# A change to a kernel

A Trainium2 kernel in Tile. Each change is traced through the code before it is run; then its result is given, and at the end why.

## The inputs

From the reference program:

~~~python
D_MODEL = 1024
BATCH = 1
SEQ = 256
DEPTH = 2
GRID_W = 64
CTX_LEN = 256
EPS = 1e-6
MLA_HEADS = 8
Q_LORA = 256
KV_LORA = 128
QK_NOPE = 64
QK_ROPE = 32
V_HEAD = 64
QK_HEAD = QK_NOPE + QK_ROPE
ROPE_BASE = 10000.0
Q_BLOCK = 128
FNET_GROUPS = 4
FNET_GROUP_DIM = 64
FNET_C = FNET_GROUPS * FNET_GROUP_DIM
CONV_C = 256
CONV_W = 31
N_BRANCH = 3
PEER_HEADS = 8
N_KEYS = 128
N_EXPERTS = N_KEYS * N_KEYS
D_KEY = 128
PEER_TOPK = 16
PEER_CHUNK = 128
KV_IN = KV_LORA + QK_ROPE
REST_SPLITS = [Q_LORA, Q_LORA + FNET_C, Q_LORA + FNET_C + 2 * CONV_C]
IN_COLS = KV_IN + Q_LORA + FNET_C + 2 * CONV_C + N_BRANCH * D_MODEL
HEAD_DIM = 64
N_HEADS = D_MODEL // HEAD_DIM
SWA_Q_HEADS = N_HEADS // 2
SWA_KV_HEADS = max(1, SWA_Q_HEADS // 4)
MOBA_HEADS = N_HEADS - SWA_Q_HEADS
SWA_WIDTH = SWA_Q_HEADS * HEAD_DIM
SWA_KV_WIDTH = SWA_KV_HEADS * HEAD_DIM
MOBA_WIDTH = MOBA_HEADS * HEAD_DIM
MIX_WIDTH = SWA_WIDTH + MOBA_WIDTH
SWA_WINDOW = 128
SWA_BLOCK = 128
MOBA_BLOCK = 256
def setup_inputs(seed=0):
    out = dict(first_inputs(seed))
    for name, value in second_inputs(seed + 1).items():
        if name != "x":
            out[name + "_2"] = value
    return out
def setup_inputs(seed=0):
    import zlib
    import numpy as np
    out = dict(_drawn_inputs(seed))
    spreads = {}
    factors = {'ctx': 3.669,
     'g_norm1': 6.839,
     'g_ckv': 8.0,
     'g_cq': 8.0,
     'g_qn': 8.0,
     'g_kn': 8.0,
     'b_dw': 6.181,
     'g_cln': 8.0,
     'b_cln': 8.0,
     'g_norm2': 4.405,
     'ada_b_2': 8.919,
     'mix_b_in_2': 20.298,
     'attn_sinks_2': 18.407,
     'group_gain_2': 22.096,
     'norm_pre_2': 6.517,
     'norm_post_2': 7.055}
    for name, (base, spread) in spreads.items():
        noise = np.random.default_rng([zlib.crc32(name.encode()), seed]).standard_normal(out[name].shape)
        drawn = base * np.exp(spread * noise) if base else spread * noise
        out[name] = __import__('jax').numpy.asarray(drawn.astype(out[name].dtype))
    for name, factor in factors.items():
        out[name] = (out[name] * factor).astype(out[name].dtype)
    return out
~~~

## The kernel

This version passes the check below. Parts that the changes do not touch are left out, as marked.

~~~python
import math
from contextlib import ExitStack
import numpy as np
import concourse.bass as bass
import concourse.bacc as bacc
import concourse.tile as tile
from concourse import mybir
from concourse.bass_utils import run_bass_kernel_spmd
F32 = mybir.dt.float32
F32R = mybir.dt.float32r
U32 = mybir.dt.uint32
I32 = mybir.dt.int32
AF = mybir.ActivationFunctionType
OP = mybir.AluOpType
AX = mybir.AxisListType
PSUM = bass.MemoryType.PSUM
DRAM = bass.MemoryType.DRAM
P = 128
D = 1024
T = 256
L = 2
EPS = 1e-6
NH = 8
QKH = 96
DFF = 2816
NF = DFF // P
NEG = -1e30
LOW = -3.0e38
STAIR = [16 // (i + 1) for i in range(16)]
NCAND = sum(STAIR)
SHIFT = 383
def _layout(parts):
    off, o = {}, 0
    for name, n in parts:
        off[name] = (o, o + n)
        o += n
    return off, o
VOFF, NV = _layout(
# ... lines 39 to 47 left out
COFF, NC = _layout(
# ... lines 49 to 53 left out
NCR = COFF["cs"][0]
def _constants():
    c = np.zeros((P, NC), np.float32)
    def put(name, a):
        a = np.asarray(a, np.float32)
        c[: a.shape[0], COFF[name][0] : COFF[name][0] + a.shape[1]] = a
# ... lines 60 to 65 left out
    col = np.tile(np.arange(64, dtype=np.float32), rows)
# ... lines 67 to 69 left out
    sgn = np.tile(np.concatenate([-np.ones(8), np.ones(8)]), 2)
# ... lines 71 to 74 left out
    cs = np.zeros((P, 2, P))
# ... lines 76 to 80 left out
    at = 2 * np.pi * (np.outer(kt, kt) % T) / T
# ... lines 82 to 92 left out
    return c
def _blocks(w, cols=None):
    k, m = w.shape
    return w.reshape(k // P, P, m // P, P).transpose(2, 1, 0, 3)
def _pieces(w):
    k, m = w.shape
    return np.ascontiguousarray(
        w.reshape(k // P, P, m // P, P).transpose(2, 0, 1, 3).reshape(-1, 8, P, P).transpose(0, 2, 1, 3)
    )
def _col(v):
    return np.asarray(v).reshape(-1, P).T
def prepare(i):
# ... lines 105 to 110 left out
    def put(name, v):
        vecs[:, VOFF[name][0] : VOFF[name][1]] = v
    sel = {}
    q = np.arange(160, 416)
    zf = np.arange(416, 672)
    za, zgt = np.arange(672, 928), np.arange(928, 1184)
    zg = np.arange(1184, 4256)
    wincols = np.concatenate([np.arange(128), q, zf, zgt, za, zg])
    kcol = np.arange(512, 640).reshape(2, 64)
    mixcols = np.concatenate(
        [np.arange(512), kcol[0], kcol[0], kcol[1], kcol[1], np.arange(640, 768), np.arange(768, 1280),
         np.arange(1280, 1792), np.arange(1792, 2304)]
    )
    for l in range(L):
# ... lines 125 to 138 left out
    a["vecs"] = vecs
    def mod(w):
        n = w.shape[1] // 512
        w = w.reshape(2, 4, P, n, 2, T).transpose(3, 4, 0, 2, 1, 5)
        return np.ascontiguousarray(w).reshape(n * 4, P, 8, P)
# ... lines 144 to 174 left out
    a["wmi"] = np.concatenate([_pieces(i["mix_w_in_2"][l][:, mixcols]) for l in range(L)])
    a["wmo"] = np.concatenate([_pieces(i["mix_w_out_2"][l]) for l in range(L)])
    a["gqk"] = np.stack([i["g_qn"], i["g_kn"]], axis=1)
    a["sinks"] = i["attn_sinks_2"]
    a["relb"] = i["rel_bias_2"]
    return {k: np.ascontiguousarray(v) for k, v in a.items()}
def interleave(main, filler, ratio):
    owed = 0.0
    for cost in main:
        owed += cost * ratio
        while owed > 0:
            c = next(filler, None)
            if c is None:
                owed = -1e18
                break
            owed -= c
class Kernel:
    def __init__(self, tc, A, out, ctx, stop=None):
        self.tc, self.nc, self.A, self.out, self.ctx, self.stop = tc, tc.nc, A, out, ctx, stop
        self.n = 0
        self.filler = iter(())
    def fill(self, n):
        for _ in range(n):
            next(self.filler, None)
    def uid(self, s):
        self.n += 1
        return f"{s}_{self.n}"
    def pool(self, name, bufs=1, **k):
        return self.tc.tile_pool(name=name, bufs=bufs, reuse_waits="tile", **k)
    def t(self, pool, shape, tag, dt=F32, bufs=None):
        return pool.tile(shape, dt, name=self.uid(tag), tag=tag, bufs=bufs)
    def ps(self, tag):
        return self.t(self.psum, [P, 512], tag, bufs=self.psb[tag])
    def v(self, name):
        a, b = VOFF[name]
        return self.vecs[:, a:b]
    def c(self, name):
        a, b = COFF[name]
        return self.consts[:, a:b]
    def cload(self, tile_, name, n=1):
        a = COFF[name][0]
        self.nc.sync.dma_start(tile_, self.A["consts"][:, a : a + tile_.shape[1]])
    def setup(self):
        nc, A = self.nc, self.A
        e = self.ctx.enter_context
        self.cp = e(self.pool("cp"))
        self.wp = e(self.pool("wp"))
        self.sm = e(self.pool("sm"))
        self.psum = e(self.pool("psum", space=PSUM))
        self.dram = e(self.pool("dram", space=DRAM))
        self.psb = {"mm": 3, "sc": 2, "tr": 1, "nm": 1, "ad": 1}
        cp = self.cp
        self.consts = self.t(cp, [P, NCR], "consts")
        self.vecs = self.t(cp, [P, NV], "vecs")
        ct = self.t(cp, [P, 8, 3], "ct")
        nc.sync.dma_start(ct, A["ct"])
        nc.sync.dma_start(self.consts, A["consts"][:, 0:NCR])
# ... lines 232 to 239 left out
        nc.scalar.activation(th, ct, AF.Tanh, scale=0.5)
# ... lines 241 to 248 left out
        self.mod1 = [self.t(cp, [P, 48, 2], f"mod1_{l}") for l in range(L)]
        self.mod2 = [self.t(cp, [P, 72, 1], f"mod2_{l}") for l in range(L)]
    def split(self, src, h, l):
        self.nc.scalar.activation(h, src, AF.Copy)
        self.nc.vector.tensor_sub(l, src, h.bitcast(F32))
    def raw(self, ap):
        r = self.t(self.wp, [P, 8, P], "raw", bufs=5)
        self.nc.sync.dma_start(r, ap)
        return r
    def piece(self, ap):
        r = self.raw(ap)
        h = self.t(self.wp, [P, 8, P], "wh", F32R, bufs=2)
        l = self.t(self.wp, [P, 8, P], "wl", F32R, bufs=2)
        self.split(r, h, l)
        return h, l
    def stream(self, name, first):
        state = {}
        def get(blk):
            p = blk // 8
            if state.get("p") != p:
                state["p"], state["t"] = p, self.piece(self.A[name][first + p])
            h, l = state["t"]
            return h[:, blk % 8], l[:, blk % 8]
        return get
    def mm3(self, out, wh, wl, xh, xl, start, stop):
        mm = self.nc.tensor.matmul
        mm(out, wh, xh, start=start, stop=False)
        mm(out, wh, xl, start=False, stop=False)
        mm(out, wl, xh, start=False, stop=stop)
    def linear(self, get, nk, ms, rhs, evac, n=T):
        for m in ms:
            blocks = [get(m * nk + k) if nk != 8 else None for k in range(0)]
            pss = [self.ps("mm") for _ in rhs]
            for k in range(nk):
                wh, wl = get(m * nk + k)
                for ps, (xh, xl) in zip(pss, rhs):
                    self.mm3(ps[:, :n], wh, wl, xh(k), xl(k), k == 0, k == nk - 1)
            evac(m, *[ps[:, :n] for ps in pss])
    def adaln(self, name, first, groups, mod, cpad, bias, ns):
        nc = self.nc
        for g in groups:
            pm = self.ps("ad")
# ... lines 291 to 303 left out
            pt = self.ps("ad")
# ... lines 305 to 317 left out
            yield 1.0
    def gains(self, mod, s, g, gv, tag):
        o = self.t(self.sm, [P, 8], tag)
        self.nc.vector.scalar_tensor_tensor(o, mod[:, 8 * g : 8 * g + 8, s], 1.0, gv, op0=OP.add, op1=OP.mult)
        return o
    def sumsq_begin(self):
        return {"ps": self.ps("nm"), "n": 0}
    def sumsq_add(self, st, ap, last):
        nc = self.nc
        sq = self.t(self.sm, [P, T], "sq", bufs=3)
        nc.scalar.activation(sq, ap, AF.Square)
        nc.tensor.matmul(st["ps"][:, :T], self.ones, sq, start=st["n"] == 0, stop=last)
        st["n"] += 1
    def rstd_of(self, ps, n):
# ... lines 332 to 338 left out
            )
        r = self.t(self.sm, [P, 2], "dgr", bufs=2)
        nc.gpsimd.tensor_tensor(r, dg, self.nhalf[:, 0:2], op=OP.pow)
        dm = self.t(self.sm, [P, 2, P], "dm", bufs=2)
        for i in range(2):
            nc.vector.tensor_scalar(dm[:, i, :], self.ident, r[:, i : i + 1], math.sqrt(n), op0=OP.mult, op1=OP.mult)
        rb = self.ps("nm")
        for i in range(2):
            nc.tensor.matmul(rb[:, i * P : (i + 1) * P], self.ones, dm[:, i, :], start=True, stop=True)
        return rb[:, :T]
    def rms(self, aps, n):
        st = self.sumsq_begin()
        for j, ap in enumerate(aps):
            self.sumsq_add(st, ap, j == len(aps) - 1)
        return self.rstd_of(st["ps"][:, :T], n)
    def scaled_split(self, x, rb, a, sh, h, l):
        nc = self.nc
        u = self.t(self.sm, [P, T], "nu", bufs=3)
        nc.vector.scalar_tensor_tensor(u, x, a, rb, op0=OP.mult, op1=OP.mult)
        if sh is None:
            nc.scalar.activation(h, u, AF.Copy)
            nc.vector.tensor_sub(l, u, h.bitcast(F32))
        else:
            nc.scalar.activation(h, u, AF.Identity, bias=sh)
            nc.vector.scalar_tensor_tensor(l, u, sh, h.bitcast(F32), op0=OP.add, op1=OP.subtract)
    def norm_mod(self, cols, a, sh, h, l):
        x = [self.xt[:, d, cols] for d in range(8)]
        rb = self.rms(x, D)
        for d in range(8):
            self.scaled_split(x[d], rb, a[:, d : d + 1], sh[:, d : d + 1], h(d), l(d))
    def qk_norm(self, pool, t, nh, ssq_extra=None):
        pass
    def rope(self, z, tt, pool, shape3):
        nc = self.nc
        n = shape3
# ... lines 374 to 385 left out
        nc.vector.tensor_tensor(z, z, tmp, op=OP.add)
    def transpose_heads(self, src, dst, rows):
        nc = self.nc
        for h0 in (0, 4):
            pt = self.ps("tr")
            for j in range(4):
                nc.tensor.transpose(pt[:rows, j * P : (j + 1) * P], src[:, h0 + j, :], self.ident)
            src_v = pt[:rows, :].rearrange("p (a b) -> p a b", a=4)
            if h0 == 0:
                nc.scalar.activation(dst(h0), src_v, AF.Copy)
            else:
                nc.vector.tensor_copy(dst(h0), src_v)
    def kv_part(self, l, st):
        nc, mp = self.nc, self.mp
        ckv, krT = st["ckv"], st["krT"]
        wukv = self.t(self.wp, [P, 8, P], "raw", bufs=5).rearrange("p a b -> p (a b)")
        nc.sync.dma_start(wukv, self.A["wukv"][l])
        rb = self.rms([ckv], 128)
        cn = ckv
        nc.vector.scalar_tensor_tensor(cn, ckv, self.v(f"gckv{l}"), rb, op0=OP.mult, op1=OP.mult)
        for tt in range(2):
            tile_i = 2 * st["s"] + tt
            kr = self.t(mp, [P, 1, 32], "kr", bufs=2)
            pt = self.ps("tr")
            nc.tensor.transpose(pt[:, 0:32], krT[:, tt * P : (tt + 1) * P], self.ident[:32, :32])
            nc.scalar.activation(kr[:, 0, :], pt[:, 0:32], AF.Copy)
            ssr = self.t(mp, [P, 2], "ssr", bufs=2)
            j32 = self.t(mp, [P, 32], "j32", bufs=1)
            nc.vector.scalar_tensor_tensor(
                j32, kr[:, 0, :], 1.0, kr[:, 0, :], op0=OP.mult, op1=OP.mult, accum_out=ssr[:, 0:1]
            )
            nc.vector.tensor_tensor(kr[:, 0, :], kr[:, 0, :], self.gqk[:, 1, 64:96], op=OP.mult)
            if st["s"] == 0:
                self.rope(kr, tt, mp, 1)
            kt = self.t(mp, [P, 8, QKH], "kt", bufs=1)
            sq = self.t(mp, [P, 4, T], "w4", bufs=2).rearrange("p a b -> p (a b)")[:, 0:512].rearrange("p (h c) -> p h c", h=8)
            for half in range(2):
                pk = self.ps("sc")
                nc.tensor.matmul(
                    pk, cn[:, tt * P : (tt + 1) * P], wukv[:, half * 512 : half * 512 + 512], start=True, stop=True
                )
                pv = pk.rearrange("p (h c) -> p h c", h=4)
                hh = slice(4 * half, 4 * half + 4)
                nc.scalar.activation(self.vsb[:, tile_i, hh, :], pv[:, :, 64:128], AF.Copy)
                nc.scalar.activation(sq[:, hh, :], pv[:, :, 0:64], AF.Square)
                nc.vector.tensor_copy(kt[:, hh, 0:64], pv[:, :, 0:64])
            ss = self.t(mp, [P, 8], "ss", bufs=2)
            nc.vector.tensor_reduce(ss, sq, axis=AX.X, op=OP.add)
            nc.vector.tensor_scalar(ss, ss, ssr[:, 0:1], 1.0 / QKH, op0=OP.add, op1=OP.mult)
            nc.gpsimd.tensor_scalar(ss, ss, EPS, None, op0=OP.add)
            rk = self.t(mp, [P, 8], "rk", bufs=2)
            nc.gpsimd.tensor_tensor(rk, ss, self.nhalf[:, 0:8], op=OP.pow)
            nc.vector.tensor_tensor(
                kt[:, :, 0:64], kt[:, :, 0:64], rk.unsqueeze(2).to_broadcast([P, 8, 64]), op=OP.mult
            )
            nc.vector.tensor_tensor(
                kt[:, :, 0:64], kt[:, :, 0:64], self.gqk[:, 1, 0:64].unsqueeze(1).to_broadcast([P, 8, 64]), op=OP.mult
            )
            nc.vector.tensor_tensor(
                kt[:, :, 64:96], kr.to_broadcast([P, 8, 32]), rk.unsqueeze(2).to_broadcast([P, 8, 32]), op=OP.mult
            )
            self.transpose_heads(kt, lambda h0: self.kT[:QKH, h0 : h0 + 4, tile_i * P : (tile_i + 1) * P], QKH)
    def q_part(self, l, st):
        nc, mp = self.nc, self.mp
        cq = st["cq"]
        rb = self.rms([cq[:, 0], cq[:, 1]], 256)
# ... lines 452 to 466 left out
                pq = self.ps("sc")
# ... lines 468 to 486 left out
        return qT
    def attention(self, l, st):
        nc, mp = self.nc, self.mp
        qT = self.q_part(l, st)
        kts = [0, 1, 2, 3] if st["s"] == 0 else [2, 3]
        nk = len(kts) * P
        k0 = kts[0] * P
        scale = QKH ** -0.5
        aoh = self.t(mp, [P, 4, T], "aoh", F32R, bufs=1)
        aol = self.t(mp, [P, 4, T], "aol", F32R, bufs=1)
        st["ao"] = (aoh, aol)
        yield 6.0
        for hp in range(4):
            po = self.ps("nm")
            for h in (2 * hp, 2 * hp + 1):
                o0 = 64 * (h % 2)
                for qt in range(2):
                    sc = self.ps("sc")
                    nc.tensor.matmul(
                        sc[:, :nk], qT[:QKH, h, qt * P : (qt + 1) * P], self.kT[:QKH, h, k0 : k0 + nk], start=True, stop=True
                    )
                    p = self.softmax(mp, sc[:, :nk], nk, scale)
                    pt = self.ps("tr")
                    for j in range(len(kts)):
                        nc.tensor.transpose(pt[:, j * P : (j + 1) * P], p[:, j * P : (j + 1) * P], self.ident)
                    pT = self.t(mp, [P, 4, P], "pT", bufs=2)
                    nc.scalar.activation(pT.rearrange("p a b -> p (a b)")[:, :nk], pt[:, :nk], AF.Copy)
                    for j, kt in enumerate(kts):
                        nc.tensor.matmul(
                            po[o0 : o0 + 64, qt * P : (qt + 1) * P], self.vsb[:, kt, h, :], pT[:, j, :],
                            start=j == 0, stop=j == len(kts) - 1,
                        )
                    yield 2.0
            nc.scalar.activation(aoh[:, hp], po[:, :T], AF.Copy)
            nc.vector.tensor_sub(aol[:, hp], po[:, :T], aoh[:, hp].bitcast(F32))
    def softmax(self, pool, sc, nk, scale):
        nc = self.nc
        mx = self.t(self.sm, [P, 4], "mx", bufs=4)
        nc.vector.reduce_max(mx[:, 0:1], sc, axis=AX.X)
        nc.vector.tensor_scalar(mx[:, 1:2], mx[:, 0:1], -scale, None, op0=OP.mult)
        p = self.t(pool, [P, 512], "p", bufs=2)
        nc.scalar.activation(p[:, :nk], sc, AF.Exp, bias=mx[:, 1:2], scale=scale, accum_out=mx[:, 2:3])
        nc.vector.reciprocal(mx[:, 3:4], mx[:, 2:3])
        nc.vector.tensor_scalar(p[:, :nk], p[:, :nk], mx[:, 3:4], None, op0=OP.mult)
        return p
    def fnet(self, l, st):
        nc, mp = self.nc, self.mp
        zf = st["zf"]
        cs = self.t(mp, [P, T], "cs", bufs=1)
        self.cload(cs, "cs")
        ctn = self.t(mp, [P, 4, T], "w4", bufs=2)
        self.cload(ctn.rearrange("p a b -> p (a b)"), "ct")
        ab = self.t(mp, [P, 4, T], "w4", bufs=2).rearrange("p (a b) c -> p a b c", a=2)
        for cc in range(2):
            for tt in range(2):
                pz = self.ps("sc")
                nc.tensor.matmul(pz[:, :T], zf[:, cc, tt * P : (tt + 1) * P], cs, start=True, stop=True)
                nc.scalar.activation(ab[:, tt, cc, :], pz[:, :T], AF.Copy)
        fh = self.t(mp, [P, 2, T], "fh", F32R, bufs=1)
        fl = self.t(mp, [P, 2, T], "fl", F32R, bufs=1)
        st["f"] = (fh, fl)
        for cc in range(2):
            pf = self.ps("sc")
            for tt in range(2):
                for j in range(2):
                    nc.tensor.matmul(
                        pf[:, :T], ab[:, tt, cc, j * P : (j + 1) * P], ctn[:, 2 * j + tt, :],
                        start=tt == 0 and j == 0, stop=tt == 1 and j == 1,
                    )
            nc.scalar.activation(fh[:, cc], pf[:, :T], AF.Copy)
            nc.vector.tensor_sub(fl[:, cc], pf[:, :T], fh[:, cc].bitcast(F32))
        yield 8.0
    def conv(self, l, st):
        nc, mp = self.nc, self.mp
        u = st["u"]
        w = self.v(f"wdw{l}")
        acc = self.t(mp, [P, 4, T], "w4", bufs=2)[:, 0:2]
        for cc in range(2):
            nc.vector.tensor_scalar(
                acc[:, cc], u[:, cc, 0:T], w[:, cc * 31 : cc * 31 + 1], self.v(f"bdw{l}")[:, cc : cc + 1],
                op0=OP.mult, op1=OP.add,
            )
        for k in range(1, 31):
            for cc in range(2):
                nc.vector.scalar_tensor_tensor(
                    acc[:, cc], u[:, cc, k : k + T], w[:, cc * 31 + k : cc * 31 + k + 1], acc[:, cc],
                    op0=OP.mult, op1=OP.add,
                )
            yield 0.7
        pm = self.ps("nm")
        for cc in range(2):
            nc.tensor.matmul(pm[:, :T], self.ones, acc[:, cc], start=cc == 0, stop=cc == 1)
        for cc in range(2):
            nc.vector.scalar_tensor_tensor(
                acc[:, cc], pm[:, :T], -1.0 / 256, acc[:, cc], op0=OP.mult, op1=OP.add
            )
        rb = self.rms([acc[:, 0], acc[:, 1]], 256)
        vh = self.t(mp, [P, 2, T], "vh", F32R, bufs=1)
        vl = self.t(mp, [P, 2, T], "vl", F32R, bufs=1)
        st["v"] = (vh, vl)
        for cc in range(2):
            g, b = self.v(f"gcln{l}")[:, cc : cc + 1], self.v(f"bcln{l}")[:, cc : cc + 1]
            y = self.t(self.sm, [P, T], "nu", bufs=3)
            nc.vector.scalar_tensor_tensor(y, acc[:, cc], g, rb, op0=OP.mult, op1=OP.mult)
            nc.vector.tensor_scalar(y, y, b, None, op0=OP.add)
            th = self.t(self.sm, [P, T], "sq", bufs=3)
            nc.scalar.activation(th, y, AF.Tanh, scale=0.5)
            nc.vector.scalar_tensor_tensor(y, th, 1.0, y, op0=OP.add, op1=OP.mult)
            nc.scalar.activation(vh[:, cc], y, AF.Copy, scale=0.5)
            nc.vector.scalar_tensor_tensor(
                vl[:, cc], y, 0.5, vh[:, cc].bitcast(F32), op0=OP.mult, op1=OP.subtract
            )
        yield 4.0
    def mixer(self, l):
        nc = self.nc
        with ExitStack() as es:
            mp = self.mp = es.enter_context(self.pool(f"mp{l}"))
            self.gqk = self.t(mp, [P, 2, QKH], "gqk")
            nc.sync.dma_start(
                self.gqk.rearrange("p a b -> p (a b)"), self.A["gqk"][l].rearrange("a b -> (a b)").partition_broadcast(P)
            )
            self.kT = self.t(mp, [P, 8, 512], "kT")
            self.vsb = self.t(mp, [P, 4, 8, 64], "vsb")
            for s in (1, 0):
                self.mixer_stream(l, s)
    def mixer_stream(self, l, s):
        nc, mp = self.nc, self.mp
        st = {"s": s}
        cols = slice(s * T, s * T + T)
        mod = self.mod1[l]
        a = self.gains(mod, s, 1, self.v(f"g1{l}"), f"ga{s}")
        h = self.t(mp, [P, 2, 8, T], "hs", F32R, bufs=2)
        self.norm_mod(cols, a, mod[:, 0:8, s], lambda d: h[:, 0, d], lambda d: h[:, 1, d])
        rhs = (lambda k: h[:, 0, k], lambda k: h[:, 1, k])
        st["ckv"] = self.t(mp, [P, T], "ckv", bufs=1)
        st["krT"] = self.t(mp, [32, T], "krT", bufs=1)
        win = self.stream("win", 33 * l)
        def e0(m, ps):
            nc.scalar.activation(st["ckv"], ps, AF.Copy)
        self.linear(win, 8, [0], [rhs], e0)
        kr = self.t(self.wp, [P, 8, P], "raw", bufs=5)[:, :, 0:32]
        nc.sync.dma_start(kr, self.A["wkr"][l])
        krh = self.t(self.wp, [P, 8, P], "wh", F32R, bufs=2)[:, :, 0:32]
        krl = self.t(self.wp, [P, 8, P], "wl", F32R, bufs=2)[:, :, 0:32]
        self.split(kr, krh, krl)
        pk = self.ps("mm")
        for k in range(8):
            self.mm3(pk[:32, :T], krh[:, k], krl[:, k], rhs[0](k), rhs[1](k), k == 0, k == 7)
        nc.scalar.activation(st["krT"], pk[:32, :T], AF.Copy)
        self.kv_part(l, st)
        if l == 1 and s == 1:
            return
        cq = st["cq"] = self.t(mp, [P, 2, T], "cq", bufs=1)
        zf = st["zf"] = self.t(mp, [P, 2, T], "zf", bufs=1)
        u = st["u"] = self.t(mp, [P, 2, T + 30], "u", bufs=1)
        nc.gpsimd.memset(u[:, :, 0:15], 0.0)
        nc.gpsimd.memset(u[:, :, T + 15 : T + 30], 0.0)
        tg = self.t(mp, [P, 4, T], "w4", bufs=2)[:, 0:2]
        def e1(m, ps):
            j = (m - 1) % 2
            if m < 3:
                nc.scalar.activation(cq[:, j], ps, AF.Copy)
            elif m < 5:
                nc.scalar.activation(zf[:, j], ps, AF.Copy)
            elif m < 7:
                nc.scalar.activation(tg[:, j], ps, AF.Tanh, scale=0.5)
                nc.vector.tensor_scalar(tg[:, j], tg[:, j], 0.5, 0.5, op0=OP.mult, op1=OP.add)
            else:
                nc.vector.tensor_tensor(u[:, j, 15 : 15 + T], ps, tg[:, j], op=OP.mult)
        self.linear(win, 8, range(1, 9), [rhs], e1)
        zg = self.t(mp, [P, 24, T], "zg", bufs=1)
        def e2(m, ps):
            nc.scalar.activation(zg[:, m - 9], ps, AF.Tanh, scale=0.5)
        def zgen():
            for m in range(9, 33):
                self.linear(win, 8, [m], [rhs], e2)
                self.fill(2)
                yield 2.6
        def chain():
            cg = self.conv(l, st)
            yield from self.fnet(l, st)
            for c in self.attention(l, st):
                yield c
                for _ in range(2):
                    yield next(cg, 0.0)
            yield from cg
        z = zgen()
        interleave(chain(), z, 1.0)
        for _ in z:
            pass
        m = self.t(mp, [P, 2, 8, T], "hs", F32R, bufs=2)
        wb = self.stream("wb", 8 * l)
        for d in range(8):
            acc = None
            for b, (act, k0, nk) in enumerate(((st["ao"], 0, 4), (st["f"], 4, 2), (st["v"], 6, 2))):
                ps = self.ps("mm")[:, :T]
                for k in range(nk):
                    wh, wl = wb(d * 8 + k0 + k)
                    self.mm3(ps, wh, wl, act[0][:, k], act[1][:, k], k == 0, k == nk - 1)
                t = self.t(self.sm, [P, T], "nu" if b == 0 else "sq", bufs=3)
                nc.vector.scalar_tensor_tensor(t, zg[:, b * 8 + d], 1.0, ps, op0=OP.add, op1=OP.mult)
                if acc is None:
                    acc = t
                else:
                    nc.vector.tensor_tensor(acc, acc, t, op=OP.add)
            nc.scalar.activation(m[:, 0, d], acc, AF.Copy, scale=0.5)
            nc.vector.scalar_tensor_tensor(
                m[:, 1, d], acc, 0.5, m[:, 0, d].bitcast(F32), op0=OP.mult, op1=OP.subtract
            )
        wo = self.stream("wout", 8 * l)
        def e3(d, ps):
            nc.vector.scalar_tensor_tensor(
                self.xt[:, d, cols], ps, mod[:, 16 + d, s : s + 1], self.xt[:, d, cols], op0=OP.mult, op1=OP.add
            )
        self.linear(wo, 8, range(8), [(lambda k: m[:, 0, k], lambda k: m[:, 1, k])], e3)
    def topk(self, l, tt, tp, qT, sk, gd):
        nc = self.nc
        cols = slice(tt * P, (tt + 1) * P)
        s = self.t(tp, [P, 16, P], "s", bufs=1)
        for hp in range(4):
            ps = self.ps("sc")
            for j in range(2):
                nc.tensor.matmul(
# ... lines 710 to 787 left out
        pt = self.ps("sc")
# ... lines 789 to 799 left out
                pg = self.ps("sc")
# ... lines 801 to 816 left out
    def peer(self, l, budget):
        nc, A = self.nc, self.A
        nt = 512 if l == 0 else T
        ns = nt // T
        mod = self.mod1[l]
        gd = self.t(self.dram, [nt // 32, P, P, 32], f"gd{l}")
        ad = self.t(self.dram, [32, P, 4, nt], f"ad{l}")
        with ExitStack() as es:
            pp = es.enter_context(self.pool(f"pp{l}"))
            h2h = self.t(pp, [P, 8, nt], "h2h", F32R)
            h2l = self.t(pp, [P, 8, nt], "h2l", F32R)
            with self.pool(f"tp{l}") as tp:
                sk = self.t(tp, [P, 8, 256], "sk")
                nc.sync.dma_start(sk, A["sk"][l])
                for s in range(ns):
                    a = self.gains(mod, s, 4, self.v(f"g2{l}"), f"ga{s}")
                    cols = slice(s * T, s * T + T)
                    self.norm_mod(cols, a, mod[:, 24:32, s], lambda d: h2h[:, d, cols], lambda d: h2l[:, d, cols])
                rhs = (lambda k: h2h[:, k], lambda k: h2l[:, k])
                qT = self.t(tp, [P, 8, nt], "qT")
                def eq(m, ps):
                    nc.scalar.activation(qT[:, m], ps, AF.Copy)
                self.linear(self.stream("wqry", 8 * l), 8, range(8), [rhs], eq, n=nt)
                ust = self.stream("ut", P * l)
                def ublock(pool, b0):
                    a4 = self.t(pool, [P, 4, nt], "a4", bufs=2)
                    for j in range(4):
                        def eu(m, ps, j=j):
                            nc.scalar.activation(a4[:, j], ps, AF.Gelu_apprx_tanh)
                        self.linear(ust, 8, [b0 + j], [rhs], eu, n=nt)
                        yield a4
                def tk():
                    for tt in range(nt // P):
                        yield from self.topk(l, tt, tp, qT, sk, gd)
                tg = tk()
                done = False
                nb = 0
                while not done and nb < 32:
                    for a4 in ublock(tp, 4 * nb):
                        owed = budget
                        while owed > 0:
                            c = next(tg, None)
                            if c is None:
                                done = True
                                break
                            owed -= c
# ... lines 863 to 867 left out
            with self.pool(f"vp{l}") as vp:
                def prep(b):
                    g4 = self.t(vp, [P, nt // 32, 4, 32], "g4", bufs=2)
                    nc.sync.dma_start(
                        g4.rearrange("a t b c -> a t (b c)"), gd[:, :, 4 * b : 4 * b + 4, :].rearrange("t a b c -> a t (b c)")
                    )
                    wh = self.t(vp, [P, 4, nt], "w4h", F32R, bufs=2)
                    wl = self.t(vp, [P, 4, nt], "w4l", F32R, bufs=2)
                    if b < nb:
                        a4 = self.t(vp, [P, 4, nt], "a4", bufs=2)
                        nc.sync.dma_start(a4, ad[b])
                        src = [a4] * 4
                    else:
                        src = ublock(vp, 4 * b)
                    for j, a4 in enumerate(src):
                        av = a4[:, j].rearrange("a (t c) -> a t c", c=32)
                        nc.vector.tensor_tensor(av, av, g4[:, :, j, :], op=OP.mult)
                        self.split(a4[:, j], wh[:, j], wl[:, j])
                    return wh, wl
                def ev(d, ps):
                    for s in range(ns):
                        cols = slice(s * T, s * T + T)
                        nc.vector.scalar_tensor_tensor(
                            self.xt[:, d, cols], ps[:, cols], mod[:, 40 + d, s : s + 1], self.xt[:, d, cols],
                            op0=OP.mult, op1=OP.add,
                        )
                    if d % 2 == 1:
                        self.fill(1)
                nxt = prep(0)
                for b in range(32):
                    wh, wl = nxt
                    if b + 1 < 32:
                        nxt = prep(b + 1)
                    self.linear(
                        self.stream("vt", (l * 32 + b) * 4), 4, range(8),
                        [(lambda k: wh[:, k], lambda k: wl[:, k])], ev, n=nt,
                    )
    def pre(self, l, j, pool):
        mod = self.mod2[l]
        a = self.gains(mod, 0, 3 * j + 1, self.v(f"npre{l}")[:, 8 * j : 8 * j + 8], "ga0")
        h = self.t(pool, [P, 2, 8, T], "h", F32R, bufs=1)
        self.norm_mod(slice(0, T), a, mod[:, 24 * j : 24 * j + 8, 0], lambda d: h[:, 0, d], lambda d: h[:, 1, d])
        return (lambda k: h[:, 0, k], lambda k: h[:, 1, k])
    def post(self, l, j, y, st, half):
        nc = self.nc
        g = self.t(self.sm, [P, 8], "gp")
        nc.vector.scalar_tensor_tensor(
            g, self.mod2[l][:, 24 * j + 16 : 24 * j + 24, 0], 0.5 if half else 1.0,
            self.v(f"npost{l}")[:, 8 * j : 8 * j + 8], op0=OP.mult, op1=OP.mult,
        )
        rb = self.rstd_of(st["ps"][:, :T], D)
        for d in range(8):
            u = self.t(self.sm, [P, T], "nu", bufs=3)
            nc.vector.scalar_tensor_tensor(u, y[:, d], g[:, d : d + 1], rb, op0=OP.mult, op1=OP.mult)
            nc.vector.tensor_tensor(self.xt[:, d, 0:T], self.xt[:, d, 0:T], u, op=OP.add)
    def ffn(self, l, j):
        nc = self.nc
        with self.pool(f"fp{l}{j}") as fp:
            rhs = self.pre(l, 2 * j, fp)
            ah = self.t(fp, [P, NF, T], "ah", F32R)
            al = self.t(fp, [P, NF, T], "al", F32R)
            gu = self.stream("wgu", (2 * l + j) * 2 * NF)
            sg = {}
            def e(m, ps):
                if m % 2 == 0:
                    sg["t"] = self.t(fp, [P, T], "sg", bufs=2)
                    nc.scalar.activation(sg["t"], ps, AF.Silu)
                else:
                    t, k = sg["t"], m // 2
                    nc.vector.tensor_tensor(t, ps, t, op=OP.mult)
                    nc.scalar.activation(ah[:, k], t, AF.Copy)
                    nc.vector.tensor_sub(al[:, k], t, ah[:, k].bitcast(F32))
                if m % 2:
                    self.fill(1)
            self.linear(gu, 8, range(2 * NF), [rhs], e)
            y = self.t(fp, [P, 8, T], "y")
            st = self.sumsq_begin()
            def e2(d, ps):
                nc.vector.tensor_copy(y[:, d], ps)
                self.sumsq_add(st, ps, d == 7)
            self.linear(
                self.stream("wdn", (2 * l + j) * NF), NF, range(8), [(lambda k: ah[:, k], lambda k: al[:, k])], e2
            )
            self.post(l, 2 * j, y, st, True)
    def bias_tables(self, bp):
        nc = self.nc
        rb = self.t(bp, [P, 16], "relb")
        nc.vector.memset(rb, 0.0)
        nc.sync.dma_start(rb[0:32, :], self.A["relb"])
        nc.vector.memset(rb[32:33, :], NEG)
        tab = self.t(bp, [P, 16, T], "tab")
        dd = self.t(self.dram, [16, P * SHIFT], "dd")
        for g, nm in ((0, "ohs"), (1, "ohm")):
            pb = self.ps("sc")
            oh = self.t(bp, [P, 384], "oh", bufs=2)
            self.cload(oh, nm)
            nc.tensor.matmul(pb[:8, :384], rb[:, 8 * g : 8 * g + 8], oh, start=True, stop=True)
            vv = self.t(bp, [8, 384], f"bv{g}")
            nc.scalar.activation(vv, pb[:8, :384], AF.Copy)
            nc.gpsimd.dma_start(
                dd[8 * g : 8 * g + 8].rearrange("h (p w) -> h p w", w=SHIFT),
                vv[:, 0:SHIFT].unsqueeze(1).to_broadcast([8, P, SHIFT]),
            )
        for h in range(16):
            nc.sync.dma_start(
                tab[:, h, :], dd[h][127 : 127 + P * (SHIFT - 1)].rearrange("(p w) -> p w", w=SHIFT - 1)[:, 0:T]
            )
        self.tab = tab
        self.kbd = self.t(bp, [P, 6, 2, T], "kbd")
        nc.gpsimd.memset(self.kbd, 0.0)
    def mixer2(self, l):
        nc = self.nc
        with self.pool(f"xp{l}") as xp:
            sink = self.t(xp, [P, 8], "sink")
            nc.sync.dma_start(sink, self.A["sinks"][l].partition_broadcast(P))
            rhs = self.pre(l, 1, xp)
            bin_ = self.v(f"bin{l}")
            qT = self.t(xp, [P, 8, T], "qT2")
            vT = self.t(xp, [P, 5, T], "vT2")
            vs = self.t(xp, [P, 2, 5, P], "vs2")
            def e(m, ps):
                b = bin_[:, m : m + 1]
                if m < 4 or 7 <= m < 11:
                    nc.scalar.activation(qT[:, m if m < 4 else m - 3], ps, AF.Identity, bias=b)
                elif m < 6 or 11 <= m < 15:
                    c = m - 4 if m < 6 else m - 9
                    for j in range(2):
                        sl = slice(64 * j, 64 * j + 64)
                        nc.vector.tensor_scalar(self.kbd[sl, c, j, :], ps[sl, :], b[sl, :], None, op0=OP.add)
                else:
                    c = 0 if m == 6 else m - 14
                    nc.scalar.activation(vT[:, c], ps, AF.Identity, bias=b)
                    pt = self.ps("tr")
                    for tt in range(2):
                        nc.tensor.transpose(pt[:, tt * P : (tt + 1) * P], vT[:, c, tt * P : (tt + 1) * P], self.ident)
                    nc.vector.tensor_copy(vs[:, :, c, :], pt[:, :T].rearrange("p (a b) -> p a b", a=2))
# ... lines 1004 to 1012 left out
                    po = self.ps("mm")
                    for qt in range(2):
                        nk = P if qt == 0 else T
                        sc = self.ps("sc")
# ... lines 1017 to 1043 left out
                        pt = self.ps("tr")
# ... lines 1045 to 1069 left out
            st2 = self.sumsq_begin()
            def e2(d, ps):
                nc.vector.tensor_copy(y[:, d], ps)
                self.sumsq_add(st2, ps, d == 7)
            self.linear(self.stream("wmo", 8 * l), 8, range(8), [(lambda k: yh[:, k], lambda k: yl[:, k])], e2)
            self.post(l, 1, y, st2, False)
    def dump(self):
        for d in range(8):
            self.nc.sync.dma_start(self.out[:, d], self.xt[:, d, 0 : self.out.shape[2]])
    def run(self):
        self.setup()
        def m0(groups):
            return self.adaln("wmod", 0, groups, self.mod1[0], self.cpad[0], self.v("b_mod0"), 2)
        for _ in m0([2, 3, 0, 1]):
            pass
        self.filler = m0(range(4, 12))
        self.mixer(0)
        for _ in self.filler:
            pass
        if self.stop == "mix0":
            return self.dump()
        def fill(l):
            if l == 0:
                yield from self.adaln("wmod", 12, range(12), self.mod1[1], self.cpad[0], self.v("b_mod1"), 2)
            yield from self.adaln("ada", 18 * l, range(18), self.mod2[l], self.cpad[1], self.v(f"ada_b{l}"), 1)
        self.filler = fill(0)
        self.peer(0, 3.7)
        for _ in self.filler:
# ... lines 1098 to 1101 left out
        if self.stop == "mix1":
            return self.dump()
        self.peer(1, 1.5)
        if self.stop == "peer1":
            return self.dump()
        with self.pool("bp") as bp:
            self.bias_tables(bp)
            self.filler = fill(1)
            for l in range(L):
                self.ffn(l, 0)
                self.mixer2(l)
                self.ffn(l, 1)
                for _ in self.filler:
                    pass
        self.dump()
def build(arrays, stop=None):
    nc = bacc.Bacc("TRN2", target_bir_lowering=False, num_devices=1)
    A = {
        n: nc.dram_tensor(f"in_{n}", a.shape, mybir.dt.from_np(a.dtype), kind="ExternalInput").ap()
        for n, a in arrays.items()
    }
    out = nc.dram_tensor("out_0", (P, 8, T if stop is None else 512), F32, kind="ExternalOutput").ap()
    with tile.TileContext(nc) as tc, ExitStack() as ctx:
        Kernel(tc, A, out, ctx, stop).run()
    return nc
def kernel(**inputs):
    arrays = prepare(inputs)
    nc = build(arrays)
    r = run_bass_kernel_spmd(nc, [{f"in_{n}": a for n, a in arrays.items()}], core_ids=[0])
    y = np.asarray(r.results[0]["out_0"])
    return np.ascontiguousarray(y.transpose(2, 1, 0).reshape(1, T, D))
~~~

## The check

Each version is built for the chip and then run in the instruction-level simulator with its race detector on. The run must end, and the outputs must be finite and agree with the reference within bounds. A version can fail by a data race, a semaphore race, a deadlock, NaN or inf, wrong values, a read of memory that it has not written, or a refusal by the build. The simulator fills memory that was never written with NaN and refuses most reads of bytes that still belong to an earlier tile. Tile gives a tile its slot at its first write; tiles of one tag take their slots in the order in which the code first writes them, while other ready work may be reordered; a deadlock over slots is found when the kernel is built.

## Change 1, to the kernel above

~~~diff
--- before.py
+++ after.py
@@ -1,5 +1,5 @@
 import math
-from contextlib import ExitStack
+from contextlib import ExitStack, contextmanager
 import numpy as np
 import concourse.bass as bass
 import concourse.bacc as bacc
@@ -114,7 +114,7 @@
     q = np.arange(160, 416)
     zf = np.arange(416, 672)
     za, zgt = np.arange(672, 928), np.arange(928, 1184)
-    zg = np.arange(1184, 4256)
+    zg = np.arange(1184, 4256).reshape(3, 8, P).transpose(1, 0, 2).reshape(-1)
     wincols = np.concatenate([np.arange(128), q, zf, zgt, za, zg])
     kcol = np.arange(512, 640).reshape(2, 64)
     mixcols = np.concatenate(
@@ -178,7 +178,7 @@
     a["sinks"] = i["attn_sinks_2"]
     a["relb"] = i["rel_bias_2"]
     return {k: np.ascontiguousarray(v) for k, v in a.items()}
-def interleave(main, filler, ratio):
+def interleave(main, filler, ratio, drain=False):
     owed = 0.0
     for cost in main:
         owed += cost * ratio
@@ -188,6 +188,9 @@
                 owed = -1e18
                 break
             owed -= c
+    if drain:
+        for _ in filler:
+            pass
 class Kernel:
     def __init__(self, tc, A, out, ctx, stop=None):
         self.tc, self.nc, self.A, self.out, self.ctx, self.stop = tc, tc.nc, A, out, ctx, stop
@@ -204,7 +207,14 @@
     def t(self, pool, shape, tag, dt=F32, bufs=None):
         return pool.tile(shape, dt, name=self.uid(tag), tag=tag, bufs=bufs)
     def ps(self, tag):
+        if tag == "ad":
+            return self.t(self.psum0, [P, 512], tag, bufs=1)
         return self.t(self.psum, [P, 512], tag, bufs=self.psb[tag])
+    @contextmanager
+    def banks(self, **psb):
+        with self.pool(self.uid("psum"), space=PSUM) as self.psum:
+            self.psb = psb
+            yield
     def v(self, name):
         a, b = VOFF[name]
         return self.vecs[:, a:b]
@@ -220,9 +230,8 @@
         self.cp = e(self.pool("cp"))
         self.wp = e(self.pool("wp"))
         self.sm = e(self.pool("sm"))
-        self.psum = e(self.pool("psum", space=PSUM))
+        self.psum0 = e(self.pool("psum0", space=PSUM))
         self.dram = e(self.pool("dram", space=DRAM))
-        self.psb = {"mm": 3, "sc": 2, "tr": 1, "nm": 1, "ad": 1}
         cp = self.cp
         self.consts = self.t(cp, [P, NCR], "consts")
         self.vecs = self.t(cp, [P, NV], "vecs")
@@ -342,7 +351,7 @@
         dm = self.t(self.sm, [P, 2, P], "dm", bufs=2)
         for i in range(2):
             nc.vector.tensor_scalar(dm[:, i, :], self.ident, r[:, i : i + 1], math.sqrt(n), op0=OP.mult, op1=OP.mult)
-        rb = self.ps("nm")
+        rb = self.ps("sc")
         for i in range(2):
             nc.tensor.matmul(rb[:, i * P : (i + 1) * P], self.ones, dm[:, i, :], start=True, stop=True)
         return rb[:, :T]
@@ -532,7 +541,7 @@
     def fnet(self, l, st):
         nc, mp = self.nc, self.mp
         zf = st["zf"]
-        cs = self.t(mp, [P, T], "cs", bufs=1)
+        cs = self.t(mp, [P, 512], "p", bufs=2)[:, 0:T]
         self.cload(cs, "cs")
         ctn = self.t(mp, [P, 4, T], "w4", bufs=2)
         self.cload(ctn.rearrange("p a b -> p (a b)"), "ct")
@@ -560,7 +569,7 @@
         nc, mp = self.nc, self.mp
         u = st["u"]
         w = self.v(f"wdw{l}")
-        acc = self.t(mp, [P, 4, T], "w4", bufs=2)[:, 0:2]
+        acc = self.t(mp, [P, 2, T], "cacc", bufs=1)
         for cc in range(2):
             nc.vector.tensor_scalar(
                 acc[:, cc], u[:, cc, 0:T], w[:, cc * 31 : cc * 31 + 1], self.v(f"bdw{l}")[:, cc : cc + 1],
@@ -600,6 +609,7 @@
     def mixer(self, l):
         nc = self.nc
         with ExitStack() as es:
+            es.enter_context(self.banks(mm=2, sc=2, tr=2, nm=1))
             mp = self.mp = es.enter_context(self.pool(f"mp{l}"))
             self.gqk = self.t(mp, [P, 2, QKH], "gqk")
             nc.sync.dma_start(
@@ -607,20 +617,30 @@
             )
             self.kT = self.t(mp, [P, 8, 512], "kT")
             self.vsb = self.t(mp, [P, 4, 8, 64], "vsb")
-            for s in (1, 0):
-                self.mixer_stream(l, s)
-    def mixer_stream(self, l, s):
+            sc, sx = {"s": 1}, {"s": 0}
+            self.mix_in(l, sc, l == 0)
+            if l == 0:
+                interleave(self.mix_chain(l, sc), self.mix_gate(l, sc), 1.0, drain=True)
+            self.mix_in(l, sx, True)
+            def rest():
+                if l == 0:
+                    yield from self.mix_out(l, sc)
+                yield from self.mix_gate(l, sx)
+            interleave(self.mix_chain(l, sx), rest(), 1.4 if l == 0 else 1.0, drain=True)
+            for _ in self.mix_out(l, sx):
+                pass
+    def mix_in(self, l, st, full):
         nc, mp = self.nc, self.mp
-        st = {"s": s}
+        s = st["s"]
         cols = slice(s * T, s * T + T)
         mod = self.mod1[l]
         a = self.gains(mod, s, 1, self.v(f"g1{l}"), f"ga{s}")
         h = self.t(mp, [P, 2, 8, T], "hs", F32R, bufs=2)
         self.norm_mod(cols, a, mod[:, 0:8, s], lambda d: h[:, 0, d], lambda d: h[:, 1, d])
-        rhs = (lambda k: h[:, 0, k], lambda k: h[:, 1, k])
+        rhs = st["rhs"] = (lambda k: h[:, 0, k], lambda k: h[:, 1, k])
         st["ckv"] = self.t(mp, [P, T], "ckv", bufs=1)
         st["krT"] = self.t(mp, [32, T], "krT", bufs=1)
-        win = self.stream("win", 33 * l)
+        win = st["win"] = self.stream("win", 33 * l)
         def e0(m, ps):
             nc.scalar.activation(st["ckv"], ps, AF.Copy)
         self.linear(win, 8, [0], [rhs], e0)
@@ -634,7 +654,7 @@
             self.mm3(pk[:32, :T], krh[:, k], krl[:, k], rhs[0](k), rhs[1](k), k == 0, k == 7)
         nc.scalar.activation(st["krT"], pk[:32, :T], AF.Copy)
         self.kv_part(l, st)
-        if l == 1 and s == 1:
+        if not full:
             return
         cq = st["cq"] = self.t(mp, [P, 2, T], "cq", bufs=1)
         zf = st["zf"] = self.t(mp, [P, 2, T], "zf", bufs=1)
@@ -654,26 +674,28 @@
             else:
                 nc.vector.tensor_tensor(u[:, j, 15 : 15 + T], ps, tg[:, j], op=OP.mult)
         self.linear(win, 8, range(1, 9), [rhs], e1)
-        zg = self.t(mp, [P, 24, T], "zg", bufs=1)
+    def mix_gate(self, l, st):
+        st["zg"] = {}
         def e2(m, ps):
-            nc.scalar.activation(zg[:, m - 9], ps, AF.Tanh, scale=0.5)
-        def zgen():
-            for m in range(9, 33):
-                self.linear(win, 8, [m], [rhs], e2)
-                self.fill(2)
-                yield 2.6
-        def chain():
-            cg = self.conv(l, st)
-            yield from self.fnet(l, st)
-            for c in self.attention(l, st):
-                yield c
-                for _ in range(2):
-                    yield next(cg, 0.0)
-            yield from cg
-        z = zgen()
-        interleave(chain(), z, 1.0)
-        for _ in z:
-            pass
+            z = st["zg"][m - 9] = self.t(self.mp, [P, T], "zg", bufs=24)
+            self.nc.scalar.activation(z, ps, AF.Tanh, scale=0.5)
+        for m in range(9, 33):
+            self.linear(st["win"], 8, [m], [st["rhs"]], e2)
+            self.fill(2)
+            yield 2.6
+    def mix_chain(self, l, st):
+        cg = self.conv(l, st)
+        yield from self.fnet(l, st)
+        for c in self.attention(l, st):
+            yield c
+            for _ in range(2):
+                yield next(cg, 0.0)
+        yield from cg
+    def mix_out(self, l, st):
+        nc, mp = self.nc, self.mp
+        s = st["s"]
+        cols = slice(s * T, s * T + T)
+        mod = self.mod1[l]
         m = self.t(mp, [P, 2, 8, T], "hs", F32R, bufs=2)
         wb = self.stream("wb", 8 * l)
         for d in range(8):
@@ -684,7 +706,7 @@
                     wh, wl = wb(d * 8 + k0 + k)
                     self.mm3(ps, wh, wl, act[0][:, k], act[1][:, k], k == 0, k == nk - 1)
                 t = self.t(self.sm, [P, T], "nu" if b == 0 else "sq", bufs=3)
-                nc.vector.scalar_tensor_tensor(t, zg[:, b * 8 + d], 1.0, ps, op0=OP.add, op1=OP.mult)
+                nc.vector.scalar_tensor_tensor(t, st["zg"][3 * d + b], 1.0, ps, op0=OP.add, op1=OP.mult)
                 if acc is None:
                     acc = t
                 else:
@@ -693,12 +715,15 @@
             nc.vector.scalar_tensor_tensor(
                 m[:, 1, d], acc, 0.5, m[:, 0, d].bitcast(F32), op0=OP.mult, op1=OP.subtract
             )
+            yield 2.6
         wo = self.stream("wout", 8 * l)
         def e3(d, ps):
             nc.vector.scalar_tensor_tensor(
                 self.xt[:, d, cols], ps, mod[:, 16 + d, s : s + 1], self.xt[:, d, cols], op0=OP.mult, op1=OP.add
             )
-        self.linear(wo, 8, range(8), [(lambda k: m[:, 0, k], lambda k: m[:, 1, k])], e3)
+        for d in range(8):
+            self.linear(wo, 8, [d], [(lambda k: m[:, 0, k], lambda k: m[:, 1, k])], e3)
+            yield 2.6
     def topk(self, l, tt, tp, qT, sk, gd):
         nc = self.nc
         cols = slice(tt * P, (tt + 1) * P)
@@ -822,6 +847,7 @@
         gd = self.t(self.dram, [nt // 32, P, P, 32], f"gd{l}")
         ad = self.t(self.dram, [32, P, 4, nt], f"ad{l}")
         with ExitStack() as es:
+            es.enter_context(self.banks(mm=3, sc=3, nm=1))
             pp = es.enter_context(self.pool(f"pp{l}"))
             h2h = self.t(pp, [P, 8, nt], "h2h", F32R)
             h2l = self.t(pp, [P, 8, nt], "h2l", F32R)
@@ -838,8 +864,8 @@
                     nc.scalar.activation(qT[:, m], ps, AF.Copy)
                 self.linear(self.stream("wqry", 8 * l), 8, range(8), [rhs], eq, n=nt)
                 ust = self.stream("ut", P * l)
-                def ublock(pool, b0):
-                    a4 = self.t(pool, [P, 4, nt], "a4", bufs=2)
+                def ublock(b0):
+                    a4 = self.t(pp, [P, 4, nt], "a4", bufs=2)
                     for j in range(4):
                         def eu(m, ps, j=j):
                             nc.scalar.activation(a4[:, j], ps, AF.Gelu_apprx_tanh)
@@ -852,7 +878,7 @@
                 done = False
                 nb = 0
                 while not done and nb < 32:
-                    for a4 in ublock(tp, 4 * nb):
+                    for a4 in ublock(4 * nb):
                         owed = budget
                         while owed > 0:
                             c = next(tg, None)
@@ -874,11 +900,11 @@
                     wh = self.t(vp, [P, 4, nt], "w4h", F32R, bufs=2)
                     wl = self.t(vp, [P, 4, nt], "w4l", F32R, bufs=2)
                     if b < nb:
-                        a4 = self.t(vp, [P, 4, nt], "a4", bufs=2)
+                        a4 = self.t(pp, [P, 4, nt], "a4", bufs=2)
                         nc.sync.dma_start(a4, ad[b])
                         src = [a4] * 4
                     else:
-                        src = ublock(vp, 4 * b)
+                        src = ublock(4 * b)
                     for j, a4 in enumerate(src):
                         av = a4[:, j].rearrange("a (t c) -> a t c", c=32)
                         nc.vector.tensor_tensor(av, av, g4[:, :, j, :], op=OP.mult)
@@ -893,11 +919,14 @@
                         )
                     if d % 2 == 1:
                         self.fill(1)
-                nxt = prep(0)
-                for b in range(32):
+                order = list(range(32))
+                if nb < 32:
+                    order = [nb] + order[:nb] + order[nb + 1 :]
+                nxt = prep(order[0])
+                for i, b in enumerate(order):
                     wh, wl = nxt
-                    if b + 1 < 32:
-                        nxt = prep(b + 1)
+                    if i + 1 < 32:
+                        nxt = prep(order[i + 1])
                     self.linear(
                         self.stream("vt", (l * 32 + b) * 4), 4, range(8),
                         [(lambda k: wh[:, k], lambda k: wl[:, k])], ev, n=nt,
@@ -922,7 +951,7 @@
             nc.vector.tensor_tensor(self.xt[:, d, 0:T], self.xt[:, d, 0:T], u, op=OP.add)
     def ffn(self, l, j):
         nc = self.nc
-        with self.pool(f"fp{l}{j}") as fp:
+        with self.banks(mm=4, sc=2, nm=1), self.pool(f"fp{l}{j}") as fp:
             rhs = self.pre(l, 2 * j, fp)
             ah = self.t(fp, [P, NF, T], "ah", F32R)
             al = self.t(fp, [P, NF, T], "al", F32R)
@@ -977,7 +1006,7 @@
         nc.gpsimd.memset(self.kbd, 0.0)
     def mixer2(self, l):
         nc = self.nc
-        with self.pool(f"xp{l}") as xp:
+        with self.banks(mm=2, sc=2, tr=2, nm=1), self.pool(f"xp{l}") as xp:
             sink = self.t(xp, [P, 8], "sink")
             nc.sync.dma_start(sink, self.A["sinks"][l].partition_broadcast(P))
             rhs = self.pre(l, 1, xp)
@@ -1105,7 +1134,8 @@
         if self.stop == "peer1":
             return self.dump()
         with self.pool("bp") as bp:
-            self.bias_tables(bp)
+            with self.banks(sc=2):
+                self.bias_tables(bp)
             self.filler = fill(1)
             for l in range(L):
                 self.ffn(l, 0)
~~~

### Trace

1. Hunks in order.
- Import of `contextmanager`.
- `zg` weight columns reordered from (b, d) to (d, b).
- `interleave` gains `drain`.
- `ps("ad")` goes to pool `psum0`; `banks` opens a scoped PSUM pool and sets `psb`.
- `setup` opens `psum0`; the global `psum` and `psb` are removed.
- `rstd_of`: `rb` moves from tag `nm` to `sc`.
- `fnet`: `cs` moves to tag `p` (bufs=2).
- `conv`: `acc` moves from `w4` to `cacc` (bufs=1).
- `mixer`: banks mm=2, sc=2, tr=2, nm=1; the stream is split into `mix_in`, `mix_gate`, `mix_chain`, `mix_out`; `mix_out(sc)` is interleaved with `mix_chain(sx)`. Tags touched: `hs`, `zg` (24 slots), `fh`, `fl`, `aoh`, `aol`, `vh`, `vl`.
- `peer`: banks mm=3, sc=3, nm=1; `a4` moves to `pp`; block order changed.
- `ffn`, `mixer2`, `bias_tables`: scoped banks.

2. Bank totals. `psum0` holds 1 bank. mixer 2+2+2+1 = 7, peer 3+3+1 = 7, ffn 4+2+1 = 7, mixer2 7, bias 2. Each plus 1 is at most 8, the bank count given in the Trainium skill, "PSUM — Partial Sum Buffer". Tags per scope: the printed lines of `topk` use only `ps("sc")`, so peer needs no `tr`; ffn uses mm, nm, sc. `adaln` prints only `ps("ad")`, which works before any `banks` call in `run`. The remaining lines of adaln, topk, rope, rstd_of and mixer2 are left out. Banks fit.

3. Gate index. New column block j = 3d + b holds old block (b, d). `e2` stores output m under `m - 9` = 3d + b, and `mix_out` reads `st["zg"][3 * d + b]`. For d=7, b=2: 23, m=32, the last gate block. The indices agree.

4. `rb` on `sc` (2 slots). `kv_part`: `rb` is read once by the `scalar_tensor_tensor` into `cn`, before any `pk`. `norm_mod`: eight reads, no `sc` tile between. `conv`: `rb` is written and read inside the last segment with no yield. `post`: same. `q_part` lines after `rms` are left out. In the printed uses no third `sc` tile is written while `rb` still has a later reader.

5. `cs` on `p`: DMA writes columns 0:256, four matmuls read them, then softmax `p` tiles rotate. Only written columns are read. Closed by `[:, 0:T]`.

6. Tag `hs`, bufs=2, layer 0. Trace order:
- `mix_in(sc)`: tile h_sc, slot A. Its last readers are the `mix_gate(sc)` matmuls, drained in the first `interleave`.
- `mix_in(sx)`: tile h_sx, slot B. Its last readers are the `mix_gate(sx)` matmuls.
- `mix_out(sc)`: tile m_sc takes A, freed by h_sc. Its last readers are the `wout` matmuls of sc.
- `mix_out(sx)`: m_sx takes A or B after readers that are earlier in the trace.
Two tiles are live at most, and no cycle forms here.

7. Tag `zg`, 24 slots. `rest()` exhausts `mix_out(sc)` before `mix_gate(sx)` begins, so all 24 sc gates have their reads traced before the first sx gate is written. This rotation is sound.

8. Single-slot tags `fh`, `fl`, `aoh`, `aol`, `vh`, `vl`. `mix_out(sc)` reads `st["ao"]`, `st["f"]`, `st["v"]` in each of d = 0..7. The second `interleave` runs with ratio 1.4:
- Main step 1 is `fnet(sx)`, traced whole, including `nc.scalar.activation(fh[:, cc], pf[:, :T], AF.Copy)` and the `tensor_sub` into `fl`, then `yield 8.0`. owed = 11.2. Filler steps of 2.6: 8.6, 6.0, 3.4, 0.8, −1.8, so d = 0..4 of `mix_out(sc)` are traced.
- So the new `fh`, `fl` tiles (bufs=1) are first written in the trace before every read of the sc tiles `fh`, `fl` in `mix_out(sc)`. Those writes have to stall until the matmuls of d=7, b=1 finish and release the slot.
Question: does that stall close a cycle, given that other ready work may be reordered past the stalled writes?

9. What the stalled writes hold. Both `pf = self.ps("sc")` tiles (cc = 0, 1) are read only by the writes into `fh`, `fl`. With sc=2, both `sc` slots stay occupied until `fh` gets its slot. Every later `sc` tile is stuck behind them.
- Main step 2: `attention(sx)` calls `q_part`, which calls `self.rms([cq[:, 0], cq[:, 1]], 256)`. `sumsq_add` writes two `sq` tiles and matmuls into `nm`; `nm` is free enough to run. `rstd_of` then takes `rb = self.ps("sc")`, now on the blocked tag, so `rb` cannot be written; `pq = self.ps("sc")` neither. `yield 6.0`: owed = −1.8 + 8.4 = 6.6; filler: 4.0, 1.4, −1.2, so d = 5, 6, 7 are traced here.
- All d-steps of `mix_out(sc)` are thus traced before any `conv(sx)` segment and before any `aoh` write of sx.

10. What d = 0..7 of `mix_out(sc)` need.
- `mm` tiles: earlier `mm` tiles belong to `mix_in(sx)` and drain freely; the `e1` evacuations write `cq`, `zf`, `u`, `tg`, whose sc tiles were released by the end of chain(sc).
- `raw`/`wh`/`wl`: earlier tiles in `mix_in(sx)` are `win` pieces, `kr`, `wukv`, all consumed. For d = 5..7, any `raw` tile taken inside the left-out lines of `q_part` is written earlier in the tag order; its readers would stall on `sc`, but its write only needs one of 5 slots.
- `nu` and `sq` (bufs=3): the two `sq` tiles of `q_part`'s `rms` are read by the `nm` matmuls, which do not depend on `sc`. They release. A `nu` tile from `scaled_split` in `q_part` would need `rb` for its first write and would block d = 5 in tag order; `kv_part` does this projection in plain fp32 without `scaled_split`, and the lines of `q_part` are left out.
- `m` on `hs`: slot A, free by step 6.
- `wh`/`wl`: unaffected unless `q_part` uses `piece`, left out.
On the printed lines d = 0..7 can run while `pf` is held. After d=7 the sc `fh`, `fl` release, the sx writes proceed, both `sc` slots free. Step 8's question closes without a cycle in the printed code, provided the scheduler moves later ACT and DVE work ahead of the stalled writes, as the check's rules allow.

11. `aoh`, `aol`, `vh`, `vl` of sx are first written after all d-steps in the trace (step 9); `cacc` of sc is released at the end of `conv(sc)`. `w4`: `tg`, then `ctn`, `ab`; `ctn` takes the second slot, `ab` follows the release of `tg`. The `wout` steps update `xt` columns 256:512, which `mix_in(sx)` (columns 0:256) never reads; keys of sc were formed earlier. Layer 1: `mix_in(sc, False)`, no overlap, m_sx takes h_sc's slot. Values unchanged.

12. `mm=2`. `linear` takes one `mm` tile per m with one rhs. In mixer2, `po = self.ps("mm")` is held through attention; the surrounding lines are left out.

13. Peer. `a4` in `pp`, bufs=2. `prep(order[i + 1])` writes one `a4` and fully consumes it in `split`; the spill of top-k-phase tiles to `ad` is in left-out lines 863 to 867. `order` is a permutation: nb, 0..nb−1, nb+1..31. `ust` reloads piece by index, so the order is harmless; the sums into `xt` only change rounding order. `a4` now counts once (16 KiB at nt=512) across `tp` and `vp`, no rise in either phase. In `mp`, `cacc` adds 2 KiB, `cs` removes 1 KiB; the total cannot be formed.

14. Weighing. Indices, banks and `hs`/`zg` rotation hold. The riskiest new access is the write `fh[:, cc]` of sx into a one-slot tag still owed to `mix_out(sc)`, with both `sc` banks held. It is resolved by `t = self.t(self.sm, [P, T], "nu" if b == 0 else "sq", bufs=3)` and `ps("mm")` needing no `sc` tile, so the d-steps finish and release the slot. The residual danger is a slot deadlock at build time through unseen `q_part` tiles, and behind it 1 KiB more SBUF. The forecast is a narrow pass, with deadlock the leading alternative.

Verdict before the run: it passes the check (chance of passing: 52 in 100).

### Result

The version deadlocked.

~~~text
DeadlockException: Deadlock detected!
Tile ga0_1058_5408 (needed by I-5409, InstTensorScalarPtr from kernel.py::330) is waiting for a slot of tag 'ga0' of pool 'sm' (bufs=1); all of that tag's slots are held by ga0_476_2314.
Tile wh_550_2572 (needed by I-2574, InstActivation from kernel.py::261) is waiting for a slot of tag 'wh' of pool 'wp' (bufs=2); all of that tag's slots are held by wh_504_2391, wh_507_2422.
Tile nm_456_2254 (needed by I-2255, InstMatmult from kernel.py::587) is waiting for a slot of tag 'nm' of pool 'psum_46' (bufs=1); all of that tag's slots are held by nm_430_2131.
Tile raw_565_2698 (needed by I-2699, InstDMACopy from kernel.py::265) is waiting for a slot of tag 'raw' of pool 'wp' (bufs=5); all of that tag's slots are held by raw_510_2452, raw_549_2570, raw_553_2602, raw_557_2634, raw_561_2666.
If the tiles on a line above must be live at the same time, raise bufs= for their tag or give some of them another tag.
  line 1159, in kernel: nc = build(arrays)
  line 1154, in build: with tile.TileContext(nc) as tc, ExitStack() as ctx:
~~~

## Trying a fix

Line 587 is the `pm` matmul in `conv`: nm_456 waits for nm_430, the `po` of `hp` 3. The 31st `next(cg, 0.0)` falls at the fifteenth `yield 2.0`, before head 7's `qt` 1. Count: 430, three softmax rounds of five names, two gates of five, then 456. After `pm`, `rms` reaches the change's `rb = self.ps("sc")`, traced before that round's `sc`. `rb` needs `pm`, which needs `po` released; `po` needs the last `sc` tile, whose first write must follow `rb`'s. The loop closes. The ga0, wh and raw lines are likely followers: stream 0's norm needs `nm` too. A repair must keep the tail's tiles out of the `sc` order. Returning `rb` to `nm` does so for every caller; a second `nm` bank would cost another tag its bank.

~~~diff
--- before.py
+++ after.py
@@ -352,5 +352,5 @@
         for i in range(2):
             nc.vector.tensor_scalar(dm[:, i, :], self.ident, r[:, i : i + 1], math.sqrt(n), op0=OP.mult, op1=OP.mult)
-        rb = self.ps("sc")
+        rb = self.ps("nm")
         for i in range(2):
             nc.tensor.matmul(rb[:, i * P : (i + 1) * P], self.ones, dm[:, i, :], start=True, stop=True)
~~~

`pm`, the sum of squares and `rb` now take the one `nm` slot in turn after `po`. The last attention round needs only `sc`, `mx`, `p`, `tr` and `pT`, none of which the tail holds, so it finishes and frees `po`. No bank is added; scopes stay at 7 plus 1. The `fh` stall of stream 0 should clear through `mix_out`. Left over are unseen tiles in `q_part` and `mixer2` with `mm` at 2, and space. A pass is likely. Chance of passing: 84 in 100.

The patched version passed the check.

The run confirms that the slot cycle is gone; the patched version was not run on a chip. The patch cures the fault and gives up one line of the change: `rb` shares the one `nm` slot again. In the forecast, "scopes stay at 7 plus 1" does not fit `with self.banks(sc=2)`, which is 2 plus 1. The sentence that a repair "must keep the tail's tiles out of the `sc` order" is too strict: with a second `nm` slot `pm` would not wait for `po`, and that would open the loop too. Giving `mixer` a second `nm` bank and one `tr` bank is another place to mend, untested.

## Why change 1 failed

The check's rule decides the case: tiles of one tag take their slots in the order in which the code first writes them, while other ready work may be reordered. The earlier kernel traced the tail of `conv` at the same point, but its `rb` was on `nm`. The tail therefore stood nowhere in the `sc` order, and the last attention round could run ahead of it.

On a chip. The build stops while the instructions are being ordered, so no program exists and nothing reaches a chip.

The trace in hindsight. Step 4 closed too early: "`conv`: `rb` is written and read inside the last segment with no yield." It checked only whether `rb` still had readers when its slot was reused. It assumed that `rb` could always be written, and did not ask which later `sc` tiles queue behind it. No step ran `mix_chain` by hand as far as the tail of `conv`; steps 8 and 9 stop at its first two yields for stream 0. Counting 17 attention yields, 34 `next` calls and 30 tap yields places the tail inside the life of `po`, with one `sc` tile still to come; all of this is printed.

The counts of steps 8 and 9 are right (11.2, five steps, then 6.6, three steps). But step 9's "`nm` is free enough to run" was false in the failed build: `po` of stream 1 held the only `nm` slot, with `pm` waiting for it. Steps 10 and 11 likewise took it for granted that stream 1 finishes. The patched version keeps the `fh`, `fl` overlap and passes, so it was no fault in that run. Step 14 was wrong to rank it the riskiest access and to place the remaining deadlock danger in unseen `q_part` tiles.

To carry over. When a tile moves to another tag in code traced through interleaved generators, count the yields to see where its first write falls, and check whether that write waits, directly or through other tiles, for a slot or a value that can come only after a later tile of the new tag is written.
